# A change to a kernel

A Trainium2 kernel in raw Bass. Each change is traced through the code before it is run; then its result is given, and at the end why.

## The inputs

From the reference program:

~~~python
D_MODEL = 1024
BATCH = 1
SEQ = 1024
DEPTH = 1
D_MIX = D_MODEL
SB_HEADS = 8
SB_HEAD_DIM = 64
SB_WIDTH = SB_HEADS * SB_HEAD_DIM
GLA_HEADS = 4
GLA_DK = 64
GLA_DV = 128
GLA_KW = GLA_HEADS * GLA_DK
GLA_VW = GLA_HEADS * GLA_DV
GLA_GATE_RANK = 16
GLA_GATE_TAU = 16.0
GLA_CHUNK = 64
Q_BLOCK = 128
D_IN = 3 * SB_WIDTH + 2 * GLA_KW + 2 * GLA_VW + GLA_GATE_RANK
N_GROUPS = 4
EXPERTS_PER_GROUP = 8
N_EXPERTS = N_GROUPS * EXPERTS_PER_GROUP
TOP_K = 2
D_FF_EXPERT = 512
MOE_BLOCK = 128
RMS_EPS = 1e-6
kernel_name = "hymba_stickbreak_gla_hiermoe"
_drawn_inputs = setup_inputs
def setup_inputs(seed: int = 0) -> dict:
    key = jax.random.key(seed)
    ks = jax.random.split(key, 16)
    f32 = jnp.float32
    nrm = lambda k, shape, s: jax.random.normal(k, shape, f32) * s
    return {
        "x": nrm(ks[0], (BATCH, SEQ, D_MODEL), 1.0),
        "ln1_g": 1.0 + nrm(ks[1], (DEPTH, D_MODEL), 0.02),
        "w_in": nrm(ks[2], (DEPTH, D_MODEL, D_IN), D_MODEL ** -0.5),
        "gla_gate_w2": nrm(ks[3], (DEPTH, GLA_GATE_RANK, GLA_KW), GLA_GATE_RANK ** -0.5),
        "gla_gate_b": nrm(ks[4], (DEPTH, GLA_KW), 0.1),
        "gla_norm_g": 1.0 + nrm(ks[5], (DEPTH, GLA_VW), 0.02),
        "w_out": nrm(ks[6], (DEPTH, D_MIX, D_MODEL), D_MIX ** -0.5),
        "ln2_g": 1.0 + nrm(ks[7], (DEPTH, D_MODEL), 0.02),
        "w_group": nrm(ks[8], (DEPTH, D_MODEL, N_GROUPS), D_MODEL ** -0.5),
        "b_group": nrm(ks[9], (DEPTH, N_GROUPS), 0.01),
        "w_expert": nrm(ks[10], (DEPTH, D_MODEL, N_EXPERTS), D_MODEL ** -0.5),
        "b_expert": nrm(ks[11], (DEPTH, N_EXPERTS), 0.01),
        "exp_w_gate": nrm(ks[12], (DEPTH, N_EXPERTS, D_MODEL, D_FF_EXPERT), D_MODEL ** -0.5),
        "exp_w_up": nrm(ks[13], (DEPTH, N_EXPERTS, D_MODEL, D_FF_EXPERT), D_MODEL ** -0.5),
        "exp_w_down": nrm(ks[14], (DEPTH, N_EXPERTS, D_FF_EXPERT, D_MODEL), D_FF_EXPERT ** -0.5),
        "ln_f_g": 1.0 + nrm(ks[15], (D_MODEL,), 0.02),
    }
def setup_inputs(seed=0):
    import zlib
    import numpy as np
    out = dict(_drawn_inputs(seed))
    spreads = {}
    factors = {'gla_norm_g': 3.27, 'b_group': 17.548, 'b_expert': 11.849, 'ln_f_g': 8.171, 'ln2_g': 3.125}
    for name, (base, spread) in spreads.items():
        noise = np.random.default_rng([zlib.crc32(name.encode()), seed]).standard_normal(out[name].shape)
        drawn = base * np.exp(spread * noise) if base else spread * noise
        out[name] = __import__('jax').numpy.asarray(drawn.astype(out[name].dtype))
    for name, factor in factors.items():
        out[name] = (out[name] * factor).astype(out[name].dtype)
    return out
~~~

## The kernel

This version passes the check below. Parts that the changes do not touch are left out, as marked.

~~~python
from contextlib import ExitStack
import numpy as np
import concourse.bass as bass
from concourse import mybir
F32 = mybir.dt.float32
F32R = mybir.dt.float32r
I32 = mybir.dt.int32
U32 = mybir.dt.uint32
ALU = mybir.AluOpType
ACT = mybir.ActivationFunctionType
X = mybir.AxisListType.X
P = 128
T = 1024
D = 1024
NT = T // P
KD = D // P
HALF = 512
NH = T // HALF
SB_HEADS, SB_DIM = 8, 64
SB_PAIRS = SB_HEADS // 2
SB_W = SB_HEADS * SB_DIM
GLA_HEADS, DK, DV = 4, 64, 128
GLA_PAIRS = GLA_HEADS // 2
KW, VW = GLA_HEADS * DK, GLA_HEADS * DV
RANK = 16
TAU = 16.0
D_IN = 3 * SB_W + 2 * KW + 2 * VW + RANK
COL_SB_Q, COL_SB_K, COL_SB_V = 0, SB_W, 2 * SB_W
COL_G_Q = 3 * SB_W
COL_G_K = COL_G_Q + KW
COL_G_V = COL_G_K + KW
COL_G_R = COL_G_V + VW
# ... lines 33 to 39 stand in the diff
EXPERTS = GROUPS * PER_GROUP
LOGITS = GROUPS + EXPERTS
FF = 512
KF = FF // P
CAP = 96
MAX_BLOCKS = EXPERTS + 2 * T // (CAP + 1)
MAX_HALVES = (MAX_BLOCKS + 1) // 2
EPS = 1e-6
SCALE = SB_DIM ** -0.5
# ... lines 49 to 54 left out
        self.eng, self.sem, self.at, self.n = eng, sem, 0, 0
# ... lines 56 to 73 left out
def _build(nc, ctx, a):
# ... lines 75 to 77 left out
    def sem(name, c=None):
        handle = nc.alloc_semaphore(name=name)
        if passing[0]:
            front_sems.append(handle)
        return handle
# ... lines 83 to 86 left out
    ps = ctx.enter_context(nc.psum_tensor("ps", [P, 8, HALF], F32))
# ... lines 88 to 91 left out
    ident = sb("ident", [P, P])
    ones = sb("ones", [P, P])
    eps_t = sb("eps_t", [P, 1])
# ... lines 95 to 99 left out
    V = Chain(nc.vector, chain_v)
    G = Chain(nc.gpsimd, chain_g)
    A = Chain(nc.scalar, chain_a)
# ... lines 103 to 114 left out
        cat = sb("cat", [P, KD, T], F32, c0)
# ... lines 116 to 149 left out
def bank(k, i, n=HALF, p=P):
    return k["ps"][0:p, i, 0:n]
def norm_and_turn(k, c, h_hi, h_lo, xn, w):
    nc, sb, sem, a, ident, ones, V, A = (k[n] for n in ("nc", "sb", "sem", "a", "ident", "ones", "V", "A"))
    w_raw, w_first, w_hi, w_lo, whi_done, wlo_done, projd = (w[n] for n in ("raw", "first", "hi", "lo", "hi_done", "lo_done", "projd"))
    xt = sb("xt", [P, NT, D], F32, c)
    squares = sb("squares", [P, D], F32, c)
# ... lines 157 to 163 left out
    rms_done, xn_done = sem("rms_done", c), sem("xn_done", c)
    turned, hi_done, lo_done = sem("turned", c), sem("hi_done", c), sem("lo_done", c)
# ... lines 166 to 251 left out
def project(pe, k, w_hi, w_lo, h_hi, h_lo, half, out):
    cols = slice(half * HALF, (half + 1) * HALF)
    n = 0
    for kd in range(KD):
        for w, h in ((w_hi, h_hi), (w_hi, h_lo), (w_lo, h_hi)):
            mm = pe.matmul(out, w[:, kd, :], h[:, kd, cols], start=(n == 0), stop=(n == 3 * KD - 1))
            n += 1
    return mm
def stick_breaking(k, c, h_hi, h_lo, cat, w):
    nc, sb, sem, ps, a, ident = (k[n] for n in ("nc", "sb", "sem", "ps", "a", "ident"))
    w_raw, w_hi, w_lo, w_in_s, hi_done, lo_done, projd = (w[n] for n in ("raw", "hi", "lo", "in", "hi_done", "lo_done", "projd"))
    q_f, k_f, v_f = w["q"], w["k"], w["v"]
# ... lines 264 to 267 left out
    never, eye = (sb(n, [P, P], F32R, c) for n in ("never", "eye"))
# ... lines 269 to 272 left out
     pv_done, cat_done, one, mask_made, blank_w2) = (sem(n, c) for n in names)
    w_dram = a["w_in"][0].rearrange("(k p) c -> p k c", p=P)
    BANK_TURN, BANK_O, BANK_P = 4, 6, 7
    order = (*range(1, NT, 2), *range(NT - 2, -1, -2))
    STEPS = SB_PAIRS * NT
# ... lines 278 to 303 left out
    with nc.Block() as block:
# ... lines 305 to 325 left out
            def split_hi(t):
                p, j = divmod(t, 3)
                if p == 0:
                    act.wait_ge(w["first"][j], 16)
                else:
                    act.wait_ge(w_in_s[j], 16 * p)
                if t >= 2:
                    act.wait_ge(projd, 2 * t - 2)
                act.activation(w_hi[:, t % 2], w_raw[:, j], ACT.Copy).then_inc(hi_done, 1)
            def evict(n):
                p, m = divmod(n, 6)
                j, hf = divmod(m, 2)
                act.wait_ge(projd, n + 1)
                src = bank(k, BANK_O + n % 2 if p == 0 else BANK_P)
                dst = (q_f[:, p % 2], k_f[:, p % 2], v_f[:])[j]
                scale = DK ** -0.5 if p == SB_PAIRS and j == 0 else 1.0
                if p < SB_PAIRS and j < 2:
                    dst = (q_hi, k_hi)[j][:, p % 2]
                dst = dst[:, hf * HALF:(hf + 1) * HALF]
                act.activation(dst, src, ACT.Copy, scale=scale).then_inc(qkv_done, 1)
# ... lines 346 to 416 left out
            def split_lo(t):
                dve.wait_ge(hi_done, t + 1)
                dve.tensor_tensor(w_lo[:, t % 2], w_raw[:, t % 3], w_hi[:, t % 2].bitcast(F32), ALU.subtract)\
                   .then_inc(lo_done, 1)
# ... lines 421 to 474 left out
        def _(pe):
# ... lines 476 to 492 left out
            def z(g):
                p, i = g // NT, block_of(g)
                for n, (s, e) in enumerate(chunks(g)):
# ... lines 496 to 500 left out
                    for m, (q_, k_) in enumerate(((q_hi, k_hi), (q_hi, k_lo), (q_lo, k_hi))):
                        for h in range(2):
                            rows = slice(SB_DIM * h, SB_DIM * (h + 1))
# ... lines 504 to 511 left out
            def turn_v(p):
                pe.wait_ge(qkv_done, 6 * p + 6)
                for m in range(2):
                    r = turns["v", p] + m
                    if r >= 2:
                        pe.wait_ge(copied, r - 1)
                    for q in range(4):
                        mm = pe.transpose(ps[:, BANK_TURN + r % 2, q * P:(q + 1) * P],
                                          v_f[:, (4 * m + q) * P:(4 * m + q + 1) * P], ident[:])
                    mm.then_inc(turned, 1)
# ... lines 522 to 533 left out
            def values(g):
                p, i = g // NT, block_of(g)
                pe.wait_ge(copied, turns[g] + len(parts(g)))
                if g >= 1:
                    pe.wait_ge(cat_done, g)
# ... lines 539 to 565 left out
def linear_attention(k, c, h_hi, h_lo, cat, w, wo):
    nc, sb, sem, ps, a, ident, ones, V, A, G = (
        k[n] for n in ("nc", "sb", "sem", "ps", "a", "ident", "ones", "V", "A", "G"))
    w_raw, w_hi, w_lo, w_in_s, hi_done, lo_done, projd = (w[n] for n in ("raw", "hi", "lo", "in", "hi_done", "lo_done", "projd"))
    q_f, k_f, low = w["q"], w["k"], w["v"]
    wo_raw, wo_hi, wo_lo, wo_in, wohi, wolo = wo
    b_all = sb("b_all", [P, 2, T], F32, c)
    vT = sb("vT", [P, 2, T], F32, c)
    v = sb("gv", [P, NT, 2 * DV], F32, c)
    e = sb("e", [P, 2, T], F32, c)
    ql = sb("ql", [P, 2, NT, P // 2], F32, c)
    kl = sb("kl", [P, 2, T], F32, c)
    s_all = sb("s_all", [P, 2, NT, P], F32, c)
    k_dec = sb("k_dec", [P, NT, P], F32, c)
    e_last = sb("e_last", [P, NT], F32, c)
# ... lines 581 to 606 stand in the diff
        @block.sync
        def _(sp):
# ... lines 609 to 619 stand in the diff
            pool.memset(kl[:], 0.0).then_inc(made, 1)
            G.step(pool.memset(masks[:], 1.0))
            for l in range(LEVELS):
                n = 1 << l
# ... lines 624 to 631 left out
                    m = masks[:, l, :]
                G.step(pool.affine_select(out=m, in_=m, compare_op=ALU.is_ge, fill=0.0, base=0,
                                          pattern=lo, channel_multiplier=1))
                G.step(pool.affine_select(out=m, in_=m, compare_op=ALU.is_ge, fill=0.0, base=n - 1,
# ... lines 636 to 648 stand in the diff
                act.wait_ge(w_in_s[t % 3], 16 * (t // 3))
                act.wait_ge(projd, 2 * t - 2)
                act.activation(w_hi[:, t % 2], w_raw[:, t % 3], ACT.Copy).then_inc(hi_done, 1)
            def evict(n):
                t, hf = first + n // 2, n % 2
                act.wait_ge(projd, 2 * first + n + 1)
                src, cols = bank(k, half_bank(n)), slice(hf * HALF, (hf + 1) * HALF)
                if t < R0:
                    act.activation(vT[:, t - V0, cols], src, ACT.Copy).then_inc(out_done, 1)
                elif t < Q1:
                    act.activation(gate_place(0, t - R0)[:, cols], src, ACT.Sigmoid).then_inc(out_done, 1)
                elif t == Q1:
# ... lines 661 to 705 stand in the diff
                act.wait_ge(wo_in[kd], 16)
                act.activation(wo_hi[kd], wo_raw[kd], ACT.Copy).then_inc(wohi, 1)
            act.wait_ge(x_done, 4)
            A.step(act.activation(e[:], b_all[:], ACT.Abs))
            A.step(act.activation(e[:], e[:], ACT.Exp, scale=-1.0))
            act.activation(e[:], e[:], ACT.Ln, bias=1.0).then_inc(ln_done, 1)
            evict(0)
            evict(1)
            split_hi(first + 2)
# ... lines 715 to 769 stand in the diff
                dve.wait_ge(hi_done, t + 1)
                dve.tensor_tensor(w_lo[:, t % 2], w_raw[:, t % 3], w_hi[:, t % 2].bitcast(F32), ALU.subtract)\
                   .then_inc(lo_done, 1)
            def gate_0(n):
                t, hf = first + n // 2, n % 2
# ... lines 775 to 822 stand in the diff
                    else:
                        dve.wait_ge(state_done, (NT - 1) * p + t)
# ... lines 825 to 878 stand in the diff
                dve.wait_ge(small, 48)
                dve.tensor_scalar(b_all[:, pr, hf * HALF:(hf + 1) * HALF], bank(k, n), gb[:, pr:pr + 1], None,
                                  ALU.add).then_inc(x_done, 1)
            dve.wait_ge(x_done, 4)
            dve.wait_ge(ln_done, 1)
            V.step(dve.scalar_tensor_tensor(e[:], b_all[:], 0.0, e[:], ALU.min, ALU.subtract))
            for pr in range(2):
                for t in range(NT):
                    x = e[:, pr, t * P:(t + 1) * P]
                    V.mark(dve.tensor_tensor_scan(b_all[:, pr, t * P:(t + 1) * P], x, x, 0.0, ALU.add, ALU.bypass))
                if pr == 0:
                    split_lo(first + 2)
            V.join()
            to_tile_end(0)
# ... lines 893 to 939 stand in the diff
            def project(n):
                t, hf = first + n // 2, n % 2
                if hf == 0:
                    pe.wait_ge(lo_done, t + 1)
                if n in (4, 5):
                    pe.wait_ge(out_done, n - 3)
# ... lines 946 to 952 stand in the diff
                x = 0
                for kd in range(KD):
                    for w_, h in ((w_hi, h_hi), (w_hi, h_lo), (w_lo, h_hi)):
                        mm = pe.matmul(out, w_[:, t % 2, kd, :], h[:, kd, cols], start=(x == 0), stop=(x == 3 * KD - 1))
# ... lines 957 to 1033 stand in the diff
                pr, hf = divmod(n, 2)
                pe.matmul(bank(k, n), w2[:, pr * P:(pr + 1) * P], low[:, hf * HALF:(hf + 1) * HALF],
                          start=True, stop=True).then_inc(u_done, 1)
            for n in range(5):
                project(n)
            turn_v(0)
            project(5)
            diagonal(0)
            turn_k(0)
# ... lines 1043 to 1072 stand in the diff
                for kd in range(SB_PAIRS):
                    for m, (x_, w_) in enumerate(((w_hi, wo_hi), (w_lo, wo_hi), (w_hi, wo_lo))):
                        pe.matmul(bank(k, hf), x_[:, 0, kd, :], w_[kd][:, hf * HALF:(hf + 1) * HALF],
                                  start=(kd == 0 and m == 0), stop=False)
def expert_tiles(k, c, cat, raw, high, lower):
    sb, sem, a = k["sb"], k["sem"], k["a"]
# ... lines 1079 to 1094 left out
def gather_rows(pool, k, x_g, who, gathered, j):
    pool.indirect_dma_start(x_g[0:CAP, j, :], None, k["h2_dram"][:, :],
                            bass.IndirectOffsetOnAxis(ap=who[j][0:CAP, 0:1], axis=0),
                            bounds_check=T - 1, oob_is_err=False).then_inc(gathered[j], 16)
def mix_and_route(k, c, out_c, cat, cat_parts, tiles, wo, retire):
    nc, sb, sem, ps, a, ident, ones, V, G = (k[n] for n in ("nc", "sb", "sem", "ps", "a", "ident", "ones", "V", "G"))
# ... lines 1101 to 1103 left out
    halves = sb("halves", [P, 2], I32, out_c)
# ... lines 1105 to 1122 left out
    rows = sb("rows", [P, NT, 2, 4], F32, c)
# ... lines 1124 to 1130 left out
    before = sb("before", [P, P], F32, c)
# ... lines 1132 to 1153 left out
        sem(n) for n in names)
# ... lines 1155 to 1242 left out
            def powers(n):
                t0, t1 = batches[n]
                m = t1 - t0
                act.wait_ge(need_exp, 2 * n + 1)
                act.activation(e4[:, 0:m], t4[:, 0:m], ACT.Exp).then_inc(expd, 1)
                if n == 1:
                    split(w_g, g_hi, g_in, ghi, 0)
                act.wait_ge(need_exp, 2 * n + 2)
                act.activation(e2[:, t0:t1], less[:, t0:t1], ACT.Exp).then_inc(expd, 1)
            def split(tile, hi, landed, done, m):
                act.wait_ge(landed[m], 16)
                act.activation(hi[:, 4 * m:4 * m + 4], tile[:, 4 * m:4 * m + 4], ACT.Copy).then_inc(done, 1)
# ... lines 1255 to 1489 left out
    nc, sb, sem, ps, ident, G = (k[n] for n in ("nc", "sb", "sem", "ps", "ident", "G"))
    block_e, block_row, halves = tables
# ... lines 1492 to 1637 left out
            def evict(b, j, i):
                act.wait_ge(d_used, 2 * b + 2)
                act.wait_ge(where_made, 2 * b + 2)
                act.wait_ge(scattered[j], 16 * i + 16)
                act.activation(y[j][0:CAP, :], ps[0:CAP, 2:4, :].rearrange("p b n -> p (b n)"), ACT.Copy,
                               scale=weight[j][0:CAP, 0:1]).then_inc(y_done, 1)
# ... lines 1644 to 1813 left out
    nc, sb, sem, ps, a, ident = (k[n] for n in ("nc", "sb", "sem", "ps", "a", "ident"))
# ... lines 1815 to 1819 left out
    sum1, added, summed, ssd, rmsd, invd, od, stored = (
        sem(f"c_{n}") for n in ("sum1", "added", "summed", "ss", "rms", "inv", "out", "stored"))
# ... lines 1822 to 1856 left out
            def sums(t):
                dve.wait_ge(loads[t], 32)
                dve.tensor_tensor(ya[:, t], ya[:, t], yb[:, t], ALU.add).then_inc(sum1, 1)
                dve.wait_ge(sum1, t // 2 + 1)
                dve.wait_ge(x1_in[t // 4], 16)
                dve.tensor_tensor(x1[:, t], x1[:, t], ya[:, t], ALU.add).then_inc(added, 1)
# ... lines 1863 to 1902 left out
~~~

## The check

Each version is built for the chip and then run in the instruction-level simulator with its race detector on. The run must end, and the outputs must be finite and agree with the reference within bounds. A version can fail by a data race, a semaphore race, a deadlock, NaN or inf, wrong values, a read of memory that it has not written, or a refusal by the build. The simulator fills memory that was never written with NaN and refuses most reads of bytes that still belong to an earlier tile.

## Change 1, to the kernel above

~~~diff
--- before.py
+++ after.py
@@ -33,7 +33,7 @@
 COL_LR = D_IN - P
 TILE_COLS = [x * P + col for x in range(SB_PAIRS) for col in (COL_SB_Q, COL_SB_K, COL_SB_V)]
 TILE_COLS += [COL_G_Q, COL_G_K, COL_LR, COL_G_V, COL_G_V + P, COL_G_R, COL_G_R + P]
-TILE_COLS += [COL_G_Q + P, COL_G_K + P, COL_G_R + 2 * P, COL_G_R + 3 * P, COL_G_V + 2 * P, COL_G_V + 3 * P]
+TILE_COLS += [COL_G_Q + P, COL_G_K + P, COL_G_V + 2 * P, COL_G_V + 3 * P, COL_G_R + 2 * P, COL_G_R + 3 * P]
 GLA_FIRST = 3 * SB_PAIRS + 3
 LEVELS = 7
 GROUPS, PER_GROUP = 4, 8
@@ -581,26 +581,28 @@
     masks = sb("masks", [P, LEVELS, P // 2], F32, c)
     w2, gb, gn, small = (w[n] for n in ("w2", "gb", "gn", "small"))
     spare = sb("spare", [P, 1], F32, c)
-    names = "g_made g_out g_rdone g_vturn g_v g_decay g_dec_e g_dec g_kturn g_kdec g_dif g_exp g_ql g_kl g_diag g_lev " \
-            "g_pred g_upd g_state g_o g_sq g_sum g_rms g_cat g_u g_x g_ln g_gated g_cathi g_catlo".split()
+    names = "g_made g_out g_rdone g_vturn g_v g_decay g_dec_e g_dec g_kturn g_kdec g_dif g_exp g_ql g_kl g_diag g_own " \
+            "g_lev g_pred g_upd g_state g_o g_sq g_sig g_sum g_rms g_cat g_u g_x g_ln g_gated g_cathi g_catlo".split()
     (made, out_done, r_done, vturn, v_done, decay, dec_e, dec, kturn, kdec_done, dif, exp_done, ql_done, kl_done,
-     diag_done, lev_done, pred_done, upd, state_done, o_ready, sq_done, summed, rms_done, cat_done, u_done, x_done,
-     ln_done, gated, cathi, catlo) = (sem(n) for n in names)
+     diag_done, own_done, lev_done, pred_done, upd, state_done, o_ready, sq_done, sig_done, summed, rms_done, cat_done,
+     u_done, x_done, ln_done, gated, cathi, catlo) = (sem(n) for n in names)
     w_dram = a["w_in"][0].rearrange("(k p) c -> p k c", p=P)
-    PREDS = 4 + 2 * LEVELS
-    BANK_K, BANK_U = 6, 6
+    STEPS = GLA_PAIRS * LEVELS
     first = GLA_FIRST
-    V0, R0, Q1, K1, R1, V1 = first, first + 2, first + 4, first + 5, first + 6, first + 8
+    V0, R0, Q1, K1, V1, R1 = first, first + 2, first + 4, first + 5, first + 6, first + 8
     LAST = first + 10
-    HALVES = 2 * (LAST - first)
     def half_bank(n):
-        return 4 + n % 4 if n < 4 else 4 + n % 2 if n < 8 else n % 2 if n < 16 else 6 + n % 2
+        return 4 + n % 4 if n < 4 else 4 + n % 2 if n < 8 or n in (14, 15) else n % 2
+    def turn_bank(p, n):
+        return (2 if p else 6) + n
     def halves(ap, l):
         return ap.rearrange("p (b two n) -> p b two n", two=2, n=1 << l)
     def tile_halves(ap, l):
         return ap.rearrange("p (t b two n) -> p t b two n", t=NT, two=2, n=1 << l)
     def sum_banks(p, h):
-        return ps[:, 4 + 2 * h * p:6 + 2 * h * p, :]
+        return ps[:, 4 * p + 2 * h:4 * p + 2 * h + 2, :]
+    def norm_place(p, h):
+        return kl[:, h] if p else b_all[:, 0] if h else low
     def gate_place(p, h):
         return cat[:, SB_PAIRS + 2 * p + h]
     with nc.Block() as block:
@@ -609,11 +611,20 @@
             for t in range(first + 2, LAST):
                 sp.wait_ge(lo_done, t - 2)
                 sp.dma_start(w_raw[:, t % 3], w_dram[:, :, TILE_COLS[t]:TILE_COLS[t] + P]).then_inc(w_in_s[t % 3], 16)
-            sp.wait_ge(projd, 2 * LAST)
+            sp.wait_ge(lo_done, LAST)
             for kd in range(KD):
+                if kd == 3:
+                    sp.wait_ge(cat_done, 2)
+                if kd == 4:
+                    sp.wait_ge(ql_done, LEVELS)
+                    sp.wait_ge(kl_done, LEVELS)
+                    sp.wait_ge(own_done, 4)
+                    sp.wait_ge(dec, 2)
                 if kd == 6:
-                    sp.wait_ge(ql_done, GLA_PAIRS * LEVELS)
-                    sp.wait_ge(kl_done, GLA_PAIRS * LEVELS)
+                    sp.wait_ge(ql_done, STEPS)
+                    sp.wait_ge(kl_done, STEPS)
+                    sp.wait_ge(own_done, 8)
+                    sp.wait_ge(dec, 4)
                 sp.dma_start(wo_raw[kd], a["w_out"][0, kd * P:(kd + 1) * P, :]).then_inc(wo_in[kd], 16)
         @block.gpsimd
         def _(pool):
@@ -636,13 +647,15 @@
                                           pattern=hi, channel_multiplier=-1))
             pool.memset(s_all[:], 0.0).then_inc(made, 1)
             pool.wait_ge(made, 2)
-            for p in range(GLA_PAIRS):
-                for l in range(LEVELS):
-                    pool.wait_ge(exp_done, LEVELS * p + l + 1)
-                    if p or l >= 2:
-                        pool.wait_ge(lev_done, LEVELS * p + max(l - 1, 0))
-                    pool.tensor_tensor(halves(kl[:, l % 2], l)[:, :, 0, :], halves(k_f[:, p], l)[:, :, 0, :],
-                                       halves(e[:, l % 2], l)[:, :, 0, :], ALU.mult).then_inc(kl_done, 1)
+            for g in range(STEPS):
+                p, l = divmod(g, LEVELS)
+                pool.wait_ge(exp_done, g + 1)
+                if g >= 2:
+                    pool.wait_ge(lev_done, g - 1)
+                if g == LEVELS:
+                    pool.wait_ge(out_done, 12)
+                pool.tensor_tensor(halves(kl[:, g % 2], l)[:, :, 0, :], halves(k_f[:, p], l)[:, :, 0, :],
+                                   halves(e[:, g % 2], l)[:, :, 0, :], ALU.mult).then_inc(kl_done, 1)
         @block.scalar
         def _(act):
             def split_hi(t):
@@ -661,45 +674,46 @@
                     act.activation(q_f[:, 1, cols], src, ACT.Copy, scale=DK ** -0.5).then_inc(out_done, 1)
                 elif t == K1:
                     act.activation(k_f[:, 1, cols], src, ACT.Copy).then_inc(out_done, 1)
-                elif t < V1:
+                elif t < R1:
+                    act.activation(gate_place(1, t - V1)[:, cols], src, ACT.Copy).then_inc(out_done, 1)
+                else:
+                    act.wait_ge(vturn, 8)
                     act.activation(gate_place(1, t - R1)[:, cols], src, ACT.Copy).then_inc(out_done, 1)
-                else:
-                    act.wait_ge(o_ready, NT)
-                    act.activation(vT[:, t - V1, cols], src, ACT.Copy).then_inc(out_done, 1)
-            def decays(p):
-                act.wait_ge(decay, p + 1)
-                if p:
-                    act.wait_ge(state_done, p * (NT - 1))
-                act.activation(e[:, 0], b_all[:, p], ACT.Exp, scale=1.0 / TAU).then_inc(dec_e, 1)
+            def decays_0():
+                act.wait_ge(decay, 1)
+                act.activation(e[:, 0], b_all[:, 0], ACT.Exp, scale=1.0 / TAU).then_inc(dec_e, 1)
                 act.activation(e[:, 1], e[:, 1], ACT.Exp, scale=1.0 / TAU).then_inc(dec_e, 1)
-                act.activation(e_last[:], b_all[:, p, P - 1:T:P], ACT.Exp, scale=1.0 / TAU).then_inc(dec_e, 1)
-            def powers(p, l):
-                act.wait_ge(dif, 2 * (LEVELS * p + l) + 2)
-                act.activation(e[:, l % 2], e[:, l % 2], ACT.Exp, scale=1.0 / TAU).then_inc(exp_done, 1)
-            def gates_1():
-                for h, l in enumerate((LEVELS - 2, LEVELS - 1)):
-                    act.wait_ge(ql_done, l + 1)
-                    act.wait_ge(kl_done, l + 1)
-                    act.wait_ge(out_done, R1 * 2 - 2 * first + 2 * h + 2)
-                    act.activation(e[:, l % 2], gate_place(1, h), ACT.Sigmoid).then_inc(sq_done, 1)
+                act.activation(e_last[:], b_all[:, 0, P - 1:T:P], ACT.Exp, scale=1.0 / TAU).then_inc(dec_e, 1)
+            def decays_1():
+                act.wait_ge(o_ready, 1)
+                act.activation(vT[:, 0], b_all[:, 1], ACT.Exp, scale=1.0 / TAU).then_inc(dec_e, 1)
+                act.wait_ge(decay, 2)
+                act.activation(vT[:, 1], vT[:, 1], ACT.Exp, scale=1.0 / TAU).then_inc(dec_e, 1)
+                act.wait_ge(state_done, NT - 1)
+                act.activation(e_last[:], b_all[:, 1, P - 1:T:P], ACT.Exp, scale=1.0 / TAU).then_inc(dec_e, 1)
+            def powers(g):
+                act.wait_ge(dif, 2 * g + 2)
+                act.activation(e[:, g % 2], e[:, g % 2], ACT.Exp, scale=1.0 / TAU).then_inc(exp_done, 1)
+            def sigmoids_1():
+                act.wait_ge(cat_done, 2)
+                for h in range(2):
+                    act.activation(b_all[:, h], gate_place(1, h), ACT.Sigmoid).then_inc(sig_done, 1)
             def squares(p, h):
-                act.wait_ge(o_ready, NT * (p + 1))
+                act.wait_ge(o_ready, p + 1)
                 if h:
                     act.wait_ge(gated, 2 * p + 1)
-                if p == 0:
-                    act.wait_ge(r_done, 6)
-                else:
-                    act.wait_ge(ql_done, 2 * LEVELS)
-                    act.wait_ge(kl_done, 2 * LEVELS)
+                if p:
+                    act.wait_ge(ql_done, STEPS)
+                    act.wait_ge(kl_done, STEPS)
                 o = ps[:, 2 * h:2 * h + 2, :].rearrange("p b n -> p (b n)")
-                act.activation(e[:, h], o, ACT.Square).then_inc(sq_done, 1)
+                act.activation(e[:, h] if p else norm_place(0, h), o, ACT.Square).then_inc(sq_done, 1)
             def logs(p, h):
                 act.wait_ge(summed, 2 * p + h + 1)
                 s = sum_banks(p, h).rearrange("p b n -> p (b n)")
-                act.activation(kl[:, h], s, ACT.Ln, bias=k["eps_t"][:], scale=1.0 / DV).then_inc(ln_done, 1)
+                act.activation(norm_place(p, h), s, ACT.Ln, bias=k["eps_t"][:], scale=1.0 / DV).then_inc(ln_done, 1)
             def roots(p, h):
                 act.wait_ge(ln_done, 2 + 2 * p + h)
-                act.activation(kl[:, h], kl[:, h], ACT.Exp, scale=-0.5).then_inc(rms_done, 1)
+                act.activation(norm_place(p, h), norm_place(p, h), ACT.Exp, scale=-0.5).then_inc(rms_done, 1)
             def table_of(function):
                 A.step(act.activation(spare[:], ones[:, 0:1], function))
             def split_wo(kd):
@@ -715,55 +729,65 @@
             evict(2)
             evict(3)
             split_hi(first + 3)
-            decays(0)
+            decays_0()
             evict(4)
             evict(5)
             split_hi(first + 4)
-            powers(0, 0)
-            powers(0, 1)
+            powers(0)
+            powers(1)
             evict(6)
             evict(7)
             split_hi(first + 5)
-            for l in range(2, LEVELS):
-                powers(0, l)
-                evict(8 + l - 2)
-                if l % 2:
-                    split_hi(first + 6 + l // 2 - 1)
+            powers(2)
+            evict(8)
+            powers(3)
+            evict(9)
+            split_hi(first + 6)
+            powers(4)
+            evict(10)
+            powers(5)
+            evict(11)
+            split_hi(first + 7)
+            powers(6)
+            evict(12)
+            powers(7)
             evict(13)
             split_hi(first + 8)
+            powers(8)
+            squares(0, 0)
+            squares(0, 1)
             evict(14)
+            logs(0, 0)
+            logs(0, 1)
             evict(15)
+            roots(0, 0)
+            roots(0, 1)
             split_hi(first + 9)
-            gates_1()
-            for h in range(2):
-                squares(0, h)
+            powers(9)
+            decays_1()
             evict(16)
-            logs(0, 0)
+            powers(10)
             evict(17)
-            logs(0, 1)
-            for h in range(2):
-                roots(0, h)
+            powers(11)
             evict(18)
+            powers(12)
+            powers(13)
             evict(19)
-            decays(1)
-            powers(1, 0)
-            powers(1, 1)
-            for l in range(2, LEVELS):
-                powers(1, l)
-                if 3 <= l:
-                    split_wo(2 * (l - 3))
-                if 3 <= l < 6:
-                    split_wo(2 * (l - 3) + 1)
             act.wait_ge(projd, 2 * LAST)
+            for kd in range(SB_PAIRS):
+                split_wo(kd)
             act.activation(w_hi[:, 0, 0:SB_PAIRS], cat[:, 0:SB_PAIRS, 0:P], ACT.Copy).then_inc(cathi, 1)
+            sigmoids_1()
+            for kd in range(SB_PAIRS, KD - 1):
+                split_wo(kd)
             table_of(ACT.Ln)
-            for h in range(2):
-                squares(1, h)
-            split_wo(7)
-            for h in range(2):
-                logs(1, h)
-            for h in range(2):
-                roots(1, h)
+            squares(1, 0)
+            squares(1, 1)
+            split_wo(KD - 1)
+            logs(1, 0)
+            logs(1, 1)
+            roots(1, 0)
+            roots(1, 1)
         @block.vector
         def _(dve):
             def split_lo(t):
@@ -775,48 +799,61 @@
                 place = gate_place(0, t - R0)[:, hf * HALF:(hf + 1) * HALF]
                 dve.wait_ge(out_done, n + 1)
                 dve.tensor_tensor(place, bank(k, half_bank(n)), place, ALU.mult).then_inc(r_done, 1)
+            def gate_1(h):
+                dve.wait_ge(sig_done, h + 1)
+                dve.tensor_tensor(gate_place(1, h), gate_place(1, h), b_all[:, h], ALU.mult).then_inc(r_done, 1)
             def take_v(p):
+                if p:
+                    dve.wait_ge(o_ready, p)
                 for n in range(4):
                     dve.wait_ge(vturn, 4 * p + n + 1)
-                    dve.tensor_copy(v[:, 2 * n:2 * n + 2, :].rearrange("p t n -> p (t n)"), bank(k, n)).then_inc(v_done, 1)
-            def exponents(p, l):
-                bl, el = halves(b_all[:, p], l), halves(e[:, l % 2], l)
+                    dve.tensor_copy(v[:, 2 * n:2 * n + 2, :].rearrange("p t n -> p (t n)"),
+                                    bank(k, 2 + n % 2 if p else n)).then_inc(v_done, 1)
+            def exponents(g):
+                p, l = divmod(g, LEVELS)
+                bl, el = halves(b_all[:, p], l), halves(e[:, g % 2], l)
                 n, nb = 1 << l, T >> (l + 1)
                 ref = bl[:, :, 0, n - 1:n].to_broadcast([P, nb, n])
-                if l >= 2:
-                    dve.wait_ge(ql_done, LEVELS * p + l - 1)
-                    dve.wait_ge(kl_done, LEVELS * p + l - 1)
+                if g >= 2:
+                    dve.wait_ge(ql_done, g - 1)
+                    dve.wait_ge(kl_done, g - 1)
                 dve.tensor_tensor(el[:, :, 0, :], ref, bl[:, :, 0, :], ALU.subtract).then_inc(dif, 1)
                 dve.tensor_tensor(el[:, :, 1, :], bl[:, :, 1, :], ref, ALU.subtract).then_inc(dif, 1)
             def to_tile_end(p):
                 bt = b_all[:, p].rearrange("p (t n) -> p t n", n=P)
-                dve.tensor_tensor(e[:, 1].rearrange("p (t n) -> p t n", n=P), bt[:, :, P - 1:P].to_broadcast([P, NT, P]),
+                to = vT[:, 1] if p else e[:, 1]
+                if p:
+                    dve.wait_ge(kturn, 2)
+                dve.tensor_tensor(to.rearrange("p (t n) -> p t n", n=P), bt[:, :, P - 1:P].to_broadcast([P, NT, P]),
                                   bt, ALU.subtract).then_inc(decay, 1)
             def decayed(p):
                 dve.wait_ge(dec_e, 3 * p + 2)
                 dve.wait_ge(vturn, 4 * p + 4)
-                dve.tensor_tensor(vT[:, 1], k_f[:, p], e[:, 1], ALU.mult).then_inc(dec, 1)
-                dve.tensor_tensor(vT[:, 0], q_f[:, p], e[:, 0], ALU.mult).then_inc(dec, 1)
+                from_start, to_end = (vT[:, 0], vT[:, 1]) if p else (e[:, 0], e[:, 1])
+                dve.tensor_tensor(vT[:, 1], k_f[:, p], to_end, ALU.mult).then_inc(dec, 1)
+                dve.tensor_tensor(vT[:, 0], q_f[:, p], from_start, ALU.mult).then_inc(dec, 1)
                 dve.wait_ge(dec, 2 * p + 2)
             def take_k(p):
                 for n in range(2):
                     dve.wait_ge(kturn, 2 * p + n + 1)
                     if p:
-                        dve.wait_ge(o_ready, NT * p)
-                    dve.tensor_copy(k_dec[:, 4 * n:4 * n + 4, :].rearrange("p t n -> p (t n)"), bank(k, BANK_K + n))\
+                        dve.wait_ge(o_ready, p)
+                    dve.tensor_copy(k_dec[:, 4 * n:4 * n + 4, :].rearrange("p t n -> p (t n)"), bank(k, turn_bank(p, n)))\
                        .then_inc(kdec_done, 1)
-            def diagonal(p):
-                dve.wait_ge(diag_done, p + 1)
+            def own_terms(p, h):
+                dve.wait_ge(diag_done, 2 * p + h + 1)
                 if p:
-                    dve.wait_ge(o_ready, NT * p)
+                    dve.wait_ge(o_ready, p)
+                    dve.wait_ge(pred_done, 2 * (LEVELS + 2 + h))
                 eye = ident[:].bitcast(I32).unsqueeze(1).to_broadcast([P, 4, P])
-                for n in range(4):
-                    dve.copy_predicated(s_all[:, n // 2, 4 * (n % 2):4 * (n % 2) + 4, :], eye,
-                                        bank(k, n).rearrange("p (t n) -> p t n", n=P)).then_inc(pred_done, 1)
+                for n in range(2):
+                    dve.copy_predicated(s_all[:, h, 4 * n:4 * n + 4, :], eye,
+                                        bank(k, (2 if p else 2 * h) + n).rearrange("p (t n) -> p t n", n=P))\
+                       .then_inc(own_done, 1)
             def states(p):
                 dve.wait_ge(dec_e, 3 * p + 3)
                 for t in range(NT - 1):
-                    new = ps[:, BANK_U + t // 4, (t % 4) * P:(t % 4 + 1) * P]
+                    new = ps[:, turn_bank(p, t // 4), (t % 4) * P:(t % 4 + 1) * P]
                     dve.wait_ge(upd, 2 * p + 1 + t // 4)
                     if t == 0:
                         ins = dve.tensor_copy(k_dec[:, 0, :], new)
@@ -825,54 +862,48 @@
                         ins = dve.scalar_tensor_tensor(k_dec[:, t, :], k_dec[:, t - 1, :], e_last[:, t:t + 1], new,
                                                        ALU.mult, ALU.add)
                     ins.then_inc(state_done, 1)
-            def queries(p, l):
-                dve.wait_ge(exp_done, LEVELS * p + l + 1)
-                if p or l >= 2:
-                    dve.wait_ge(lev_done, LEVELS * p + max(l - 1, 0))
-                dve.tensor_tensor(ql[:, l % 2].rearrange("p t (b n) -> p t b n", n=1 << l),
+            def queries(g):
+                p, l = divmod(g, LEVELS)
+                dve.wait_ge(exp_done, g + 1)
+                if g >= 2:
+                    dve.wait_ge(lev_done, g - 1)
+                if g == LEVELS:
+                    dve.wait_ge(out_done, 10)
+                dve.tensor_tensor(ql[:, g % 2].rearrange("p t (b n) -> p t b n", n=1 << l),
                                   tile_halves(q_f[:, p], l)[:, :, :, 1, :],
-                                  tile_halves(e[:, l % 2], l)[:, :, :, 1, :], ALU.mult).then_inc(ql_done, 1)
-            def place_level(p, l):
+                                  tile_halves(e[:, g % 2], l)[:, :, :, 1, :], ALU.mult).then_inc(ql_done, 1)
+            def place_level(g):
+                p, l = divmod(g, LEVELS)
                 n, nb = 1 << l, P >> (l + 1)
-                dve.wait_ge(lev_done, LEVELS * p + l + 1)
-                dve.wait_ge(pred_done, PREDS * p + 4 + 2 * l)
+                dve.wait_ge(lev_done, g + 1)
+                dve.wait_ge(pred_done, 2 * g)
+                dve.wait_ge(own_done, 4 if g < LEVELS + 2 else 6 if g == LEVELS + 2 else 8)
+                if p:
+                    dve.wait_ge(o_ready, p)
                 for h in range(2):
                     dst = halves(s_all[:, h].rearrange("p t n -> p (t n)"), l)[:, :, 1, :]
                     dst = dst.rearrange("p (q b) n -> p q b n", q=NT)
                     msk = masks[:, l, :].bitcast(I32).rearrange("p (b n) -> p b n", n=n).unsqueeze(1)\
                         .to_broadcast([P, NT, nb, n])
-                    src = bank(k, 4 + 2 * (l % 2) + h).rearrange("p (q b n) -> p q b n", q=NT, n=n)
+                    src = bank(k, 4 + 2 * (g % 2) + h).rearrange("p (q b n) -> p q b n", q=NT, n=n)
                     dve.copy_predicated(dst, msk, src).then_inc(pred_done, 1)
-            def gates_1():
-                for h, l in enumerate((LEVELS - 2, LEVELS - 1)):
-                    dve.wait_ge(sq_done, h + 1)
-                    dve.tensor_tensor(gate_place(1, h), gate_place(1, h), e[:, l % 2], ALU.mult).then_inc(r_done, 1)
             def gate_out(p):
-                dve.wait_ge(o_ready, NT * (p + 1))
+                dve.wait_ge(r_done, 4 + 2 * p)
+                dve.wait_ge(o_ready, p + 1)
                 for h in (1, 0):
                     o = ps[:, 2 * h:2 * h + 2, :].rearrange("p b n -> p (b n)")
                     if h == 0:
-                        dve.wait_ge(sq_done, 2 * p + 3)
+                        dve.wait_ge(sq_done, 2 * p + 1)
                     dve.scalar_tensor_tensor(gate_place(p, h), o, gn[:, 2 * p + h:2 * p + h + 1], gate_place(p, h),
                                              ALU.mult, ALU.mult).then_inc(gated, 1)
             def normed(p):
                 dve.wait_ge(gated, 2 * p + 2)
                 for h in range(2):
                     dve.wait_ge(rms_done, 2 * p + h + 1)
-                    dve.tensor_tensor(gate_place(p, h), gate_place(p, h), kl[:, h], ALU.mult).then_inc(cat_done, 1)
+                    dve.tensor_tensor(gate_place(p, h), gate_place(p, h), norm_place(p, h), ALU.mult).then_inc(cat_done, 1)
             def split_wo(kd):
                 dve.wait_ge(wohi, kd + 1)
                 dve.tensor_tensor(wo_lo[kd], wo_raw[kd], wo_hi[kd].bitcast(F32), ALU.subtract).then_inc(wolo, 1)
-            def levels(p):
-                place_level(p, 0)
-                for l in range(3, LEVELS + 2):
-                    if l < LEVELS:
-                        exponents(p, l)
-                    if l <= LEVELS:
-                        queries(p, l - 1)
-                    place_level(p, l - 2)
-                    if p == 0 and l in (3, 5, 7):
-                        split_lo(first + 6 + l // 2 - 1)
             for n in range(4):
                 pr, hf = divmod(n, 2)
                 dve.wait_ge(u_done, n + 1)
@@ -893,47 +924,84 @@
             split_lo(first + 3)
             take_v(0)
             decayed(0)
-            exponents(0, 0)
-            exponents(0, 1)
+            exponents(0)
+            exponents(1)
             gate_0(4)
             gate_0(5)
             dve.wait_ge(made, 2)
             take_k(0)
-            diagonal(0)
+            own_terms(0, 0)
+            own_terms(0, 1)
             split_lo(first + 4)
-            queries(0, 0)
+            queries(0)
             gate_0(6)
-            exponents(0, 2)
+            exponents(2)
             gate_0(7)
             states(0)
-            queries(0, 1)
+            queries(1)
             split_lo(first + 5)
-            levels(0)
+            place_level(0)
+            exponents(3)
+            queries(2)
+            place_level(1)
+            split_lo(first + 6)
+            exponents(4)
+            queries(3)
+            place_level(2)
+            exponents(5)
+            queries(4)
+            place_level(3)
+            split_lo(first + 7)
+            exponents(6)
+            queries(5)
+            place_level(4)
+            exponents(7)
+            queries(6)
+            place_level(5)
+            exponents(8)
+            queries(7)
+            place_level(6)
+            split_lo(first + 8)
+            to_tile_end(1)
+            queries(8)
+            gate_out(0)
+            exponents(9)
+            place_level(7)
+            take_v(1)
+            normed(0)
             split_lo(first + 9)
-            gates_1()
-            dve.wait_ge(r_done, 6)
-            gate_out(0)
-            normed(0)
-            dve.wait_ge(cat_done, 2)
-            to_tile_end(1)
-            take_v(1)
             decayed(1)
-            exponents(1, 0)
-            exponents(1, 1)
+            exponents(10)
+            queries(9)
+            place_level(8)
+            own_terms(1, 0)
+            exponents(11)
+            queries(10)
+            place_level(9)
+            own_terms(1, 1)
+            exponents(12)
+            queries(11)
             take_k(1)
-            diagonal(1)
-            queries(1, 0)
-            exponents(1, 2)
+            place_level(10)
+            exponents(13)
+            queries(12)
             states(1)
-            queries(1, 1)
-            levels(1)
-            for kd in range(KD - 1):
+            place_level(11)
+            queries(13)
+            for kd in range(2):
+                split_wo(kd)
+            place_level(12)
+            place_level(13)
+            for kd in range(2, SB_PAIRS):
                 split_wo(kd)
             dve.wait_ge(cathi, 1)
             dve.tensor_tensor(w_lo[:, 0, 0:SB_PAIRS], cat[:, 0:SB_PAIRS, 0:P], w_hi[:, 0, 0:SB_PAIRS].bitcast(F32),
                               ALU.subtract).then_inc(catlo, 1)
+            gate_1(0)
+            gate_1(1)
             gate_out(1)
-            split_wo(KD - 1)
+            for kd in range(SB_PAIRS, KD):
+                split_wo(kd)
             normed(1)
         @block.tensor
         def _(pe):
@@ -946,7 +1014,11 @@
                 elif n in (6, 7):
                     pe.wait_ge(r_done, n - 5)
                 elif n in (8, 9):
-                    pe.wait_ge(pred_done, 4)
+                    pe.wait_ge(own_done, n - 6)
+                elif n in (14, 15):
+                    pe.wait_ge(pred_done, 14)
+                elif n in (16, 17):
+                    pe.wait_ge(ln_done, 2)
                 elif n >= 8:
                     pe.wait_ge(out_done, n - 1)
                 out, cols = bank(k, half_bank(n)), slice(hf * HALF, (hf + 1) * HALF)
@@ -957,77 +1029,98 @@
                         x += 1
                 mm.then_inc(projd, 1)
             def turn_v(p):
-                pe.wait_ge(out_done, 4 if p == 0 else HALVES)
-                if p == 0:
+                pe.wait_ge(out_done, 16 if p else 4)
+                if p:
+                    pe.wait_ge(ln_done, 3)
+                else:
                     pe.wait_ge(x_done, 4)
-                else:
-                    pe.wait_ge(cat_done, 2)
                 for n in range(4):
+                    if p and n >= 2:
+                        pe.wait_ge(v_done, 4 * p + n - 1)
                     for m in range(4):
                         t, h = 2 * n + m // 2, m % 2
-                        mm = pe.transpose(ps[:, n, m * P:(m + 1) * P], vT[:, h, t * P:(t + 1) * P], ident[:])
+                        src = gate_place(1, h) if p else vT[:, h]
+                        mm = pe.transpose(ps[:, 2 + n % 2 if p else n, m * P:(m + 1) * P], src[:, t * P:(t + 1) * P],
+                                          ident[:])
                     mm.then_inc(vturn, 1)
             def diagonal(p):
-                pe.wait_ge(v_done, 4 * p + 4)
+                pe.wait_ge(v_done, 4)
                 for t in range(NT):
                     for h in range(2):
                         rows = slice(DK * h, DK * (h + 1))
                         mm = pe.matmul(ps[:, 2 * h + t // 4, (t % 4) * P:(t % 4 + 1) * P], k_f[rows, p, t * P:(t + 1) * P],
                                        q_f[rows, p, t * P:(t + 1) * P], start=True, stop=True)
+                mm.then_inc(diag_done, 2)
+            def diagonal_of(p, h):
+                if h == 0:
+                    pe.wait_ge(v_done, 8)
+                else:
+                    pe.wait_ge(own_done, 6)
+                rows = slice(DK * h, DK * (h + 1))
+                for t in range(NT):
+                    mm = pe.matmul(ps[:, 2 + t // 4, (t % 4) * P:(t % 4 + 1) * P], k_f[rows, p, t * P:(t + 1) * P],
+                                   q_f[rows, p, t * P:(t + 1) * P], start=True, stop=True)
                 mm.then_inc(diag_done, 1)
             def turn_k(p):
                 pe.wait_ge(dec, 2 * p + 1)
-                pe.wait_ge(out_done, 4 if p == 0 else HALVES)
+                if p:
+                    pe.wait_ge(own_done, 8)
+                else:
+                    pe.wait_ge(out_done, 4)
                 for n in range(2):
                     for m in range(4):
-                        mm = pe.transpose(ps[:, BANK_K + n, m * P:(m + 1) * P], vT[:, 1, (4 * n + m) * P:(4 * n + m + 1) * P],
-                                          ident[:])
+                        mm = pe.transpose(ps[:, turn_bank(p, n), m * P:(m + 1) * P],
+                                          vT[:, 1, (4 * n + m) * P:(4 * n + m + 1) * P], ident[:])
                     mm.then_inc(kturn, 1)
             def updates(p):
                 pe.wait_ge(kdec_done, 2 * p + 2)
                 for t in range(NT - 1):
                     for h in range(2):
                         rows = slice(DK * h, DK * (h + 1))
-                        mm = pe.matmul(ps[rows, BANK_U + t // 4, (t % 4) * P:(t % 4 + 1) * P], k_dec[:, t, rows],
+                        mm = pe.matmul(ps[rows, turn_bank(p, t // 4), (t % 4) * P:(t % 4 + 1) * P], k_dec[:, t, rows],
                                        v[:, t, h * DV:(h + 1) * DV], start=True, stop=True)
                     if t in (3, NT - 2):
                         mm.then_inc(upd, 1)
-            def level(p, l):
-                pe.wait_ge(ql_done, LEVELS * p + l + 1)
-                pe.wait_ge(kl_done, LEVELS * p + l + 1)
-                if l == 0:
+            def level(g):
+                pe.wait_ge(ql_done, g + 1)
+                pe.wait_ge(kl_done, g + 1)
+                if g == 0:
                     pe.wait_ge(r_done, 4)
-                elif l == 1:
-                    pe.wait_ge(state_done, (NT - 1) * (p + 1))
+                elif g == 1:
+                    pe.wait_ge(state_done, NT - 1)
                 else:
-                    pe.wait_ge(pred_done, PREDS * p + 4 + 2 * (l - 1))
+                    pe.wait_ge(pred_done, 2 * (g - 1))
+                if g == LEVELS + 1:
+                    pe.wait_ge(out_done, 16)
                 for t in range(NT):
                     for h in range(2):
                         rows = slice(DK * h, DK * (h + 1))
-                        mm = pe.matmul(ps[:, 4 + 2 * (l % 2) + h, t * (P // 2):(t + 1) * (P // 2)],
-                                       kl[rows, l % 2, t * P:(t + 1) * P], ql[rows, l % 2, t, :], start=True, stop=True)
+                        mm = pe.matmul(ps[:, 4 + 2 * (g % 2) + h, t * (P // 2):(t + 1) * (P // 2)],
+                                       kl[rows, g % 2, t * P:(t + 1) * P], ql[rows, g % 2, t, :], start=True, stop=True)
                 mm.then_inc(lev_done, 1)
             def outputs(p):
-                pe.wait_ge(pred_done, PREDS * (p + 1))
-                if p == 0:
-                    pe.wait_ge(out_done, 16)
+                pe.wait_ge(pred_done, 2 * LEVELS * (p + 1))
+                pe.wait_ge(own_done, 4 * (p + 1))
+                pe.wait_ge(state_done, (NT - 1) * (p + 1))
                 pe.wait_ge(dec, 2 * p + 2)
-                for t in range(NT):
+                for h in (1, 0):
+                    if h == 0:
+                        pe.wait_ge(out_done, 20 if p else 14)
+                    for t in range(NT):
+                        pe.matmul(ps[:, 2 * h + t // 4, (t % 4) * P:(t % 4 + 1) * P], v[:, t, h * DV:(h + 1) * DV],
+                                  s_all[:, h, t, :], start=(t % 4 == 0), stop=False)
+                for t in range(1, NT):
                     for h in range(2):
-                        pe.matmul(ps[:, 2 * h + t // 4, (t % 4) * P:(t % 4 + 1) * P], v[:, t, h * DV:(h + 1) * DV],
-                                  s_all[:, h, t, :], start=True, stop=(t == 0))
-                    for h in range(2 if t else 0):
                         rows = slice(DK * h, DK * (h + 1))
                         mm = pe.matmul(ps[:, 2 * h + t // 4, (t % 4) * P:(t % 4 + 1) * P], k_dec[rows, t - 1, :],
-                                       vT[rows, 0, t * P:(t + 1) * P], start=False, stop=True)
-                    if t:
-                        mm.then_inc(o_ready, 2 if t == 1 else 1)
+                                       vT[rows, 0, t * P:(t + 1) * P], start=False, stop=(t % 4 == 3))
+                mm.then_inc(o_ready, 1)
             def sums(p, h):
-                pe.wait_ge(sq_done, 2 + 2 * p + h + 1)
-                if h and not p:
-                    pe.wait_ge(ln_done, 2)
+                pe.wait_ge(gated, 2 * p + 2)
+                pe.wait_ge(sq_done, 2 * p + h + 1)
+                src = e[:, h] if p else norm_place(0, h)
                 for hf in range(2):
-                    mm = pe.matmul(sum_banks(p, h)[:, hf, :], ones[:], e[:, h, hf * HALF:(hf + 1) * HALF], start=True, stop=True)
+                    mm = pe.matmul(sum_banks(p, h)[:, hf, :], ones[:], src[:, hf * HALF:(hf + 1) * HALF], start=True, stop=True)
                 mm.then_inc(summed, 1)
             pe.wait_ge(small, 48)
             for n in range(4):
@@ -1043,30 +1136,36 @@
             project(6)
             project(7)
             updates(0)
-            level(0, 0)
-            for l in range(1, LEVELS):
-                project(8 + l - 1)
-                level(0, l)
+            level(0)
+            for g in range(1, 6):
+                project(7 + g)
+                level(g)
+            level(6)
+            project(13)
+            outputs(0)
             project(14)
+            for h in range(2):
+                sums(0, h)
             project(15)
-            outputs(0)
+            level(7)
+            turn_v(1)
             project(16)
-            sums(0, 0)
+            level(8)
+            diagonal_of(1, 0)
             project(17)
-            sums(0, 1)
+            level(9)
+            diagonal_of(1, 1)
             project(18)
+            turn_k(1)
+            level(10)
+            updates(1)
+            level(11)
             project(19)
-            turn_v(1)
-            diagonal(1)
-            turn_k(1)
-            updates(1)
-            for l in range(LEVELS):
-                level(1, l)
+            level(12)
+            level(13)
             outputs(1)
             for h in range(2):
                 sums(1, h)
-            pe.wait_ge(gated, 4)
-            pe.wait_ge(sq_done, 6)
             pe.wait_ge(catlo, 1)
             pe.wait_ge(wolo, SB_PAIRS)
             for hf in range(2):
~~~

### Trace

**Step 1. Hunks in order.**
- TILE_COLS: head-pair 1 loads V before R.
- Setup: new semaphores own_done and sig_done. New half_bank, turn_bank, sum_banks and norm_place (low, b_all[:,0], kl).
- sync: w_out loads gated by lo_done, cat_done, ql/kl/own/dec.
- gpsimd: kl loop runs over g = 0..13, slot g%2.
- scalar: V1 goes to cat[:,6..7], R1 then overwrites it. New decays_1 (vT, e_last), sigmoids_1 (b_all), squares/logs/roots through norm_place, new body order.
- vector: gate_1, take_v(1) from banks 2,3, own_terms, place_level(g), new body order.
- tensor: project waits, turn_v(1) from cat, diagonal_of, outputs with one start per bank, one o_ready per pair, sums, new body order.

**Step 2. Tile numbers.** first = 15, so V1 = 21, R1 = 23, LAST = 25, n = 0..19. TILE_COLS[21..24] are G_V+2P, G_V+3P, G_R+2P, G_R+3P. evict n=12..15 writes V into gate_place(1,0..1), and n=16..19 writes R there. Columns and evictions agree.

**Step 3. Banks of the projections.** n=8..13 use banks 0,1 alternately, 14/15 use 4/5, 16..19 use 0,1. Project 8 waits own_done 2, which is both reads of own_terms(0,0). n=10 waits out_done 9, the eviction of bank 0. n=14 waits pred_done 14, so place_level(6) has read banks 4,5. Level 8 returns to 4,5 with `pe.wait_ge(out_done, 16)`. n=16 waits ln_done 2; the first Ln over e gives 1 and logs(0,0) gives 2, so banks 0,1 have been read. Level 7 uses 6,7 after pred_done 12. All ordered.

**Step 4. outputs(0).** Banks 2,3 first, after own_done 4; then banks 0,1 after out_done 14. Does one start per bank give right sums? t=0 clears the bits of the 2 KiB bank over all quadrants; t=1..3 find clear bits in their columns and overwrite; the k_dec matmuls find set bits and add. This is the first idiom for sharing a bank that the Trainium skill's page "PSUM — Partial Sum Buffer" gives. t=4 starts the other bank. Column 0 gets no state term, which is right.

**Step 5. Norm of pair 0.** squares(0,0) reads banks 0,1 while gate_out works on 2,3. squares(0,1) waits gated 1; gate_out for h=0 waits sq_done 1. sums wait gated 2 and then sq_done 1 or 2, and overwrite read banks. norm_place(0,1) is b_all[:,0]; its last reader, exponents(6), was waited for by powers(6) through dif 14. low was read by the u matmuls before x_done 4. roots wait ln_done 2 and 3. These close.

**Step 6. turn_v(1), diagonal_of and own_terms.** turn_v(1) waits out_done 16 and ln_done 3, then n=2,3 wait v_done 5,6 to reuse banks 2,3. diagonal_of(1,0) waits v_done 8, and (1,1) waits own_done 6. diag_done counts 2, 3, 4 match `2 * p + h + 1`. turn_k(1) waits own_done 8; updates(1) waits kdec_done 4; outputs(1) waits state_done 14. Evict 16, which destroys V, waits vturn 8. All ordered.

**Step 7. Deadlock?** First trip: ACT powers(0), powers(1) need exponents 0 and 1, which DVE issues before gate_0. Middle: DVE queries(7) needs exp_done 8, from powers(7) after evict(12); project(12) precedes level(5) on PE, and place_level(5) precedes queries(7). split_hi(23) needs projd 44, project(13), which precedes outputs(0). logs need sums, placed before project(15); squares precede evict(14). Pair 1: decays_1 needs decay 2, issued before gate_out(0) on DVE, and state_done 7. place_level(9) wants own_done 6, issued one place earlier; place_level(10) wants 8, likewise. Last: queries(13) needs powers(13), before evict(19); split_wo(0) on DVE needs ACT past evict(19), whose project(19) follows level(11). No cycle appears.

**Step 8. New sigmoids.** Old gates_1 on ACT had `act.wait_ge(out_done, R1 * 2 - 2 * first + 2 * h + 2)` before its Sigmoid read of gate_place(1,h): 14 and 16 under the old order. The block is removed, and that wait went with it. The new one is
`act.wait_ge(cat_done, 2)` followed by
`act.activation(b_all[:, h], gate_place(1, h), ACT.Sigmoid)`.
Its input is written by `act.activation(gate_place(1, t - R1)[:, cols], src, ACT.Copy).then_inc(out_done, 1)` on the same engine. Does another wait cover the write?

For h=0 the writers are evict 16 and 17 (out_done 17, 18). project(19) waits `out_done, n - 1` = 18 and then increments projd to 50; ACT waits projd 50. Covered.

For h=1 the writers are evict 18 and 19 (out_done 19, 20). The only wait for out_done 20 is in outputs(1), `pe.wait_ge(out_done, 20 if p else 14)`, whose o_ready ACT first waits on in squares(1,0), after the sigmoids. Between evict(19) and the Sigmoid, ACT waits on projd 50, wo_in[0..3] and cat_done 2. projd 50 knows only out_done 18. wo_in[0..3] depend on lo_done 25 and cat_done 2. cat_done 2 comes from normed(0), which waits gated 2 and rms_done, events of pair 0. None follows evict 18 or 19.

**Step 9. Does ACT program order suffice?** The Trainium skill's "VectorE: DVE Perf Modes" page says a same-engine read-after-write is not made safe by the pipeline drain and treats it as needing a semaphore, with a ScalarE accumulator output as one stale case. It also says one intervening DVE op hid the fault on the chip, and here the split_wo copies and the cathi copy intervene. Those are queue order, not a completion wait. The kernel waits on its own increments elsewhere: roots on ln_done, A.step between the Abs and Exp over e, place_level on pred_done. The read of cat[:,7] therefore lacks an ordering semaphore.

**Step 10. Remaining places.** b_all as sigmoid output: cat_done 2 closes normed(0)'s read of b_all[:,0]; exponents(13), the last reader of b_all[:,1], was waited for by dif 28. gate_1 waits sig_done; gate_out(1) waits r_done 6. sums(1) use banks 4..7 after pred_done 28 through outputs(1). The final matmuls on banks 0,1 follow sums(1,1)'s gated 4 and sq_done 4. Aliases of wo_raw and wo_hi are left out of the print.

**Step 11. Weighing.** Everything else traced is ordered. The one opening is the Sigmoid with h=1 reading evict 18/19's output of the same engine, after the out_done wait disappeared. Values would probably be right in the simulator, but the race detector should report unordered accesses to cat[:,7]. The remaining doubt is whether the detector credits ScalarE's queue order. Forecast: a data race.

Verdict before the run: it fails with a data race (chance of passing: 25 in 100).

### Result

The version failed with a data race.

~~~text
RaceCondition: Single-core race (core 0)
READ(cat) without proper synchronization with prior op WRITE(cat) which is Activation instruction #330, but this READ is only synchronized with Activation instructions through #329.
Prior Instruction I-3583 : ACT Activation wait:S[g_vturn]>=8 out=[dt.float32@cat_set+7168:[[8192, 128], [1, 512]]] in=[dt.float32@ps_set:[[4096, 128], [1, 512]], 0, 1, 0] func=ActivationFunctionType.Copy  update:S[g_out]++1
Current Instruction I-3603 : ACT Activation out=[dt.float32@b_all_set+1024:[[2048, 128], [1, 1024]]] in=[dt.float32@cat_set+7168:[[8192, 128], [1, 1024]], 0, 1, 0] func=ActivationFunctionType.Sigmoid  update:S[g_sig]++1
~~~

## Trying a fix

Step 8 found this fault. The prior write, cat_set+7168 over 512 columns, is evict(18) into gate_place(1, 1); the read is the Sigmoid with h=1. ACT is synchronized only through #329. A repair can make sigmoids_1 wait until out_done reaches 20.

~~~diff
--- before.py
+++ after.py
@@ -696,4 +696,5 @@
                 act.activation(e[:, g % 2], e[:, g % 2], ACT.Exp, scale=1.0 / TAU).then_inc(exp_done, 1)
             def sigmoids_1():
+                act.wait_ge(out_done, 20)
                 act.wait_ge(cat_done, 2)
                 for h in range(2):
~~~

Evictions 0 to 19 raise out_done to exactly 20, so the wait covers both halves of both gate tiles before either Sigmoid. evict(19) stands earlier in ACT's order and its project(19) needs nothing from sigmoids_1, so no deadlock is added. No space changes. The DVE then inherits the order through sig_done. The remaining risk is a second race that this one hid, above all in the w_out tiles, whose aliases are left out. Chance of passing: 83 in 100.

The patched version passed the check.

The run confirms that a wait for `out_done` 20 closes the race and that none was hidden behind it, the w_out tiles included; the patched version was not run on a chip. The patch cures the fault. It gives up little: the Sigmoid with h=0 needs 18, but ACT has already issued `evict(19)`. No other printed place shows the same slip.

## Why change 1 failed

The deciding rule is that queue order on one engine does not complete a write for a later read. It comes from the detector's message; the VectorE page agrees for read-after-write. Before the change, `gates_1` waited `out_done` 14 and 16. On a chip the harm is unclear: nine activations stand between `evict(18)` and the read, and the page's relief by one intervening op is for DVE.

The trace in hindsight. The forecast of a data race was right, and steps 8 and 9 decided it. The message settles the doubt of step 11: the detector does not credit ScalarE's queue order.

Step 7 is false in one detail: "place_level(9) wants own_done 6, issued one place earlier". `own_terms(1, 0)` is followed by `exponents(11)` and `queries(10)` before `place_level(9)`, so it stands three calls earlier; for `place_level(10)`, `own_terms(1, 1)` stands four earlier. The order still holds.

Step 10 left the aliases of `wo_raw` and `wo_hi` open; the patched version's check shows no fault there.

To carry over. When a change reorders producers and rewrites a reader on the same engine, list the waits that went with the removed block, and check that the reader still follows the completion of every write it reads. The reader's own wait on that count gives this, and so does a wait on another engine's count that was raised only after that engine had waited for the write, as `projd` 50 does here for `evict(16)` and `evict(17)`.
